# A change to a kernel

A Trainium2 kernel in raw Bass. Each change is traced through the code before it is run; then its result is given, and at the end why.

## The inputs

From the reference program:

~~~python
D_MODEL = 1024
BATCH = 1
SEQ = 256
DEPTH = 1
N_MIXERS = 2
ATT_HEADS = 8
ATT_HEAD_DIM = D_MODEL // ATT_HEADS
MOBA_BLOCK = 256
MOBA_TOPK = 3
MOBA_QUERY_CHUNK = 32
MLSTM_HEADS = 8
MLSTM_DV = D_MODEL // MLSTM_HEADS
MLSTM_DQK = MLSTM_DV // 2
MLSTM_CHUNK = 64
GATE_SOFTCAP = 15.0
D_FF = 4 * D_MODEL
RMS_EPS = 1e-6
N_ATTN_LAYERS = (DEPTH + N_MIXERS - 1) // N_MIXERS
N_MLSTM_LAYERS = DEPTH // N_MIXERS
DEPTH_2 = 2
CHUNK = 64
Q_BLOCK = 128
HEAD_DIM = 64
CONV_WIDTH = D_MODEL // 2
LRU_WIDTH = D_MODEL // 2
CONV_GROUPS = CONV_WIDTH // HEAD_DIM
LRU_HEADS = LRU_WIDTH // HEAD_DIM
SHORT_CONV_K = 3
LRU_CONV_K = 4
RG_C = 8.0
SB_HEADS = D_MODEL // HEAD_DIM
D_FF_2 = ((8 * D_MODEL // 3 + 255) // 256) * 256
N_MOD = 6
EPS = 1e-6
_drawn_inputs = setup_inputs
def setup_inputs(seed=0):
    out = dict(first_inputs(seed))
    for name, value in second_inputs(seed + 1).items():
        if name != "x":
            out[name + "_2"] = value
    return out
def setup_inputs(seed=0):
    import zlib
    import numpy as np
    out = dict(_drawn_inputs(seed))
    spreads = {}
    factors = {'l0_ada_b_2': 2.716,
     'l0_mix_norm_2': 8.0,
     'l0_conv_b_b_2': 64.0,
     'l0_rg_a_w_2': 3.487,
     'l0_rg_a_b_2': 64.0,
     'l0_rg_x_b_2': 64.0,
     'l0_ffn_norm_2': 64.0,
     'l1_ada_b_2': 4.141,
     'l1_mix_norm_2': 64.0,
     'l1_q_norm_2': 64.0,
     'l1_k_norm_2': 64.0,
     'l1_ffn_norm_2': 64.0,
     'l1_w_qkv_2': 2.669,
     'l1_w_out_2': 2.672}
    for name, (base, spread) in spreads.items():
        noise = np.random.default_rng([zlib.crc32(name.encode()), seed]).standard_normal(out[name].shape)
        drawn = base * np.exp(spread * noise) if base else spread * noise
        out[name] = __import__('jax').numpy.asarray(drawn.astype(out[name].dtype))
    for name, factor in factors.items():
        out[name] = (out[name] * factor).astype(out[name].dtype)
    return out
~~~

## The kernel

This version passes the check below. Parts that the changes do not touch are left out, as marked.

~~~python
from contextlib import ExitStack
import concourse.bass as bass
from concourse import mybir
F32 = mybir.dt.float32
F32R = mybir.dt.float32r
ALU = mybir.AluOpType
ACT = mybir.ActivationFunctionType
AX = mybir.AxisListType
P = 128
TOK = 256
NT = TOK // P
D = 1024
KB = D // P
CH = 512
# ... lines 15 to 18 left out
EPS = 1e-6
# ... lines 20 to 23 left out
SB_DH = D // SB_HEADS
# ... lines 25 to 30 left out
NJ_MLP = F_MLP // CH
NJ_SG = F_SG // 256
SC = P + TOK
U_QKV1 = 0
U_WO1 = U_QKV1 + 12
U_MLP = U_WO1 + 4
U_WIN = U_MLP + 4 * NJ_MLP
# ... lines 38 to 43 left out
R_CONV_A, R_CONV_B, R_CONV_BIAS, R_RG_A, R_RG_X, R_LAMBDA, N_ROWS = 0, 3, 7, 8, 9, 10, 11
def steps(text):
    return [(s[0], int(s[1:])) for s in text.split()]
# ... lines 47 to 59 stand in the diff
ADA_ORDER = tuple(range(12)), (0, 1, 2, 3, 4, 5, 8, 9, 6, 7, 10, 11)
QKV_CHUNKS = (0, 2, 1, 3, 4, 5)
# ... lines 62 to 66 left out
def block_program(nc, a, out):
    ctx = ExitStack()
    with ctx:
        def sb(name, shape, dt=F32):
            return ctx.enter_context(nc.sbuf_tensor(name, shape, dt))
        def ps(name, shape):
            return ctx.enter_context(nc.psum_tensor(name, shape, F32))
        def sem(name):
            return ctx.enter_context(nc.semaphore(name))
# ... lines 76 to 82 left out
        xn = sb("xn", [P, NT, D])
# ... lines 84 to 87 left out
        gain = sb("gain", [P, 4, D])
# ... lines 89 to 91 left out
        ones = sb("ones", [P, P])
        neg_dist = sb("neg_dist", [P, SC])
        sb_mask = sb("sb_mask", [P, P])
        cols = sb("cols", [P, LB, 16])
        silu_c = sb("silu_c", [P, KB])
        rg_w = sb("rg_w", [P, 2, LB, P])
        lam = sb("lam", [P, 10, LB])
# ... lines 99 to 104 stand in the diff
        qk_ss = sb("qk_ss", [P, 16])
        qk_rstd = sb("qk_rstd", [P, 16])
        att_max = sb("att_max", [P, 4, 2])
        att_nmax = sb("att_nmax", [P, 4, 2])
# ... lines 109 to 127 left out
        stick_keep, stick_left, stick_new = (gain[:, n, 0:2 * SC] for n in range(3))
# ... lines 129 to 145 left out
        acc = ps("acc", [P, 4, CH])
        ub = ps("ub", [P, 2, CH])
        tp = ps("tp", [P, 2, CH])
        o_bank = [acc[:, b, :] for b in range(4)] + [ub[:, 0, :], ub[:, 1, :], tp[:, 0, :], tp[:, 1, :]]
        def acc_tile(t):
            return acc[:, 2 * t:2 * t + 2, :].rearrange("p b n -> p (b n)")
# ... lines 152 to 160 left out
        def out_pairs(n):
            b = slice(2 * n, 2 * n + 2)
            if n < 2:
# ... lines 164 to 188 stand in the diff
        lo_done = sem("lo_done")
        w_used = sem("w_used")
        half_done = sem("half_done")
        tile0_done = sem("tile0_done")
# ... lines 193 to 198 left out
        ada_out = sem("ada_out")
        ada_gain_done = sem("ada_gain_done")
        consts = sem("consts")
        pool_chain = sem("pool_chain")
        dve_chain = sem("dve_chain")
        act_chain = sem("act_chain")
        cols_T = sem("cols_T")
        cols_done = sem("cols_done")
        lam_exp = sem("lam_exp")
        lam_done = sem("lam_done")
# ... lines 209 to 214 stand in the diff
        xn_done = sem("xn_done")
# ... lines 216 to 218 left out
        x_ready = sem("x_ready")
# ... lines 220 to 240 left out
        z_ready = sem("z_ready")
# ... lines 242 to 247 stand in the diff
        so_ready = sem("so_ready")
# ... lines 249 to 257 left out
        post_scaled = sem("post_scaled")
# ... lines 259 to 287 left out
        gains = [a["norm_mix_pre"][0], a["norm_mix_post"][0], a["norm_ffn_pre"][0], a["norm_ffn_post"][0],
                 a["l0_mix_norm_2"], a["l0_ffn_norm_2"], a["l1_mix_norm_2"], a["l1_ffn_norm_2"]]
        H0 = {"mlp": 0, 0: NJ_MLP, 1: NJ_MLP + NJ_SG}
        C0 = {"qkv1": 0, "win": 4, "qkv2": 5}
        T0 = {"qkv1": 0, "win": 1, "qkv2": 2}
        SG_U = (U_SG0, U_SG1)
        S0 = {0: 0, 1: NJ_SG - 1}
        def parts_to(u, i=None, per=0):
            return plus(2 * u, i, 2 * per)
# ... lines 297 to 300 left out
        def _(sp):
# ... lines 302 to 327 left out
            def load_ada(slot, rb, cols_of, before=None, i=None, per=0):
# ... lines 329 to 332 left out
                sp.dma_start(ada_slot[slot].unsqueeze(1), src).then_inc(ada_loaded[slot], 16)
            def load_mix(n):
                if n >= 6:
                    sp.wait_ge(mix_used, n - 5)
                sp.dma_start(mix_slot[n % 6], ada_w[0][:, n // 2, n % 2 * D:(n % 2 + 1) * D]).then_inc(mix_loaded[n % 6], 16)
            def load_gain(n):
                sp.dma_start(gain[:, n % 4, :], gains[n].partition_broadcast(P)).then_inc(gain_loaded[n], 16)
# ... lines 340 to 347 stand in the diff
            proj_T_half(U_QKV1 + 3, qkv1, QKV_CHUNKS[1] * CH + HALF)
# ... lines 349 to 355 left out
            for dst, src in vectors:
                sp.dma_start(dst, src).then_inc(rows_loaded, 16)
            small = []
# ... lines 359 to 365 stand in the diff
                    small.append((rg_w[q, g, :, q], a[name].rearrange("(b e) i j -> e i b j", e=2)[e]))
            for c in range(2, 6):
                for h in range(2):
                    u, col = U_QKV1 + 2 * c + h, QKV_CHUNKS[c] * CH
# ... lines 370 to 440 left out
            for c in range(6):
# ... lines 442 to 448 stand in the diff
            sp.wait_ge(stored, 16 * len(parts))
        @block.gpsimd
        def _(pool):
            n_chain = [0]
            def chained(ins):
                n_chain[0] += 1
                ins.then_inc(pool_chain, 1)
                pool.wait_ge(pool_chain, n_chain[0])
# ... lines 457 to 461 left out
            n_rstd = [0]
            def row_rstd(tiles=(0, 1)):
                for t in tiles:
                    n_rstd[0] += 1
                    pool.wait_ge(sq_done, n_rstd[0])
# ... lines 467 to 480 stand in the diff
            chained(pool.affine_select(out=ident[:, :], in_=ident[:, :], compare_op=ALU.not_equal, fill=1.0,
# ... lines 482 to 488 stand in the diff
                              allow_small_or_imprecise_dtypes=True))
            chained(pool.memset(sb_mask[:, :], 0.0))
            pool.affine_select(out=sb_mask[:, :], in_=sb_mask[:, :], compare_op=ALU.is_ge, fill=NEG, base=-1,
                               pattern=[[-1, P]], channel_multiplier=1).then_inc(consts, 1)
            for lo, n, q0 in ((0, P, 0), (P, TOK, P)):
                part = neg_dist[:, lo:lo + n]
                pool.affine_select(out=part, in_=part, compare_op=ALU.is_ge, fill=NEG, base=q0,
                                   pattern=[[-1, n]], channel_multiplier=1).then_inc(consts, 1)
# ... lines 497 to 510 stand in the diff
            start_sums(1, 2)
            row_rstd()
            pool.wait_ge(ada_gain_done, 3)
            chained(pool.memset(stick_new, 0.0))
            for last in (P - 1, SC - 1, SC + P - 1):
                pool.memset(stick_new[:, last:last + 1], 1.0).then_inc(new_sticks, 1)
            row_rstd()
        @block.scalar
        def _(act):
            n_chain = [0]
            def chained(ins):
                n_chain[0] += 1
                ins.then_inc(act_chain, 1)
                act.wait_ge(act_chain, n_chain[0])
            def split_hi(u, i=None, per=0):
                if u >= U_END:
                    return
                for v in range(2 * u, 2 * u + (1 if u == 0 else 2)):
                    split_part(v, i, per)
            def split_part(v, i=None, per=0):
                act.wait_ge(w_loaded[v % SLOTS], plus(16 * (v // SLOTS + 1), i, 16 * 2 * per // SLOTS))
                if v >= SLOTS:
                    act.wait_ge(w_used, plus(v - SLOTS + 1, i, 2 * per))
                act.activation(w_hi[:, v % SLOTS, :], w_raw[:, v % SLOTS, :], ACT.Copy).then_inc(hi_done, 1)
# ... lines 535 to 542 stand in the diff
            n_norm = [0]
            def norm(u, layer=None, parts=(0, 0, 0, 0)):
                k = n_norm[0]
# ... lines 546 to 553 stand in the diff
                        act.wait_ge(x_ready, 2 * (k - 1) + t + 1)
# ... lines 555 to 594 stand in the diff
                    if layer and c == 10:
                        act.wait_ge(x_ready, 8)
                    act.wait_ge(ada_sum, 12 * layer + n + 1)
                    dst = mod[:, c * CH:(c + 1) * CH] if c < 10 else gate_ffn[:, (c - 10) * CH:(c - 9) * CH]
                    act.activation(dst, sum_bank(12 * layer + n), ACT.Copy).then_inc(ada_out, 1)
# ... lines 600 to 604 left out
            def copy_features(u, bank, dst, b):
                act.wait_ge(w_used, parts_to(u + 2))
                act.activation(dst[:, b:b + 3:2, :], bank.rearrange("p (b n) -> p b n", n=TOK), ACT.Copy).then_inc(cT_a, 1)
            def copy_T(dst, ct, b, scale=1.0):
                act.wait_ge(cT0, ct + 1)
                act.activation(dst[:, b:b + 2, :], chunk_banks(ct)[:, 0, :].rearrange("p (b n) -> p b n", n=TOK),
                               ACT.Copy, scale=scale).then_inc(cT_a, 1)
# ... lines 612 to 617 stand in the diff
                    split_hi(U_QKV1 + n)
                elif step == "X":
                    act.wait_ge(cols_T, 1)
                    act.activation(cols[:, :, 0:N_ROWS], ub[:, 0, 0:64].rearrange("p (b r) -> p b r", r=16)[:, :, 0:N_ROWS],
                                   ACT.Copy).then_inc(cols_done, 1)
# ... lines 623 to 628 stand in the diff
                elif step == "E" and n < 4:
                    copy_features(U_QKV1 + 2 * n, acc[:, 2 * (n % 2), :], qkT, 4 * QKV_CHUNKS[n])
# ... lines 631 to 634 left out
                elif step == "A":
                    act.wait_ge(s_max, n + 1)
                    r = n % 4
                    for t, lo, w in ((0, 0, P), (1, P, TOK)):
                        act.activation(prob[:, r, lo:lo + w], prob[:, r, lo:lo + w], ACT.Exp, scale=DH ** -0.5,
                                       bias=att_nmax[:, r, t:t + 1], accum_out=att_sum[:, r, t:t + 1]).then_inc(s_exp, 1)
                elif step == "W":
                    act.wait_ge(pT_ready, n + 1)
                    act.activation(probT[:, n, :], tp[:, n % 2, 0:SC], ACT.Copy).then_inc(pT_copied, 1)
# ... lines 644 to 651 stand in the diff
                act.wait_ge(w_used, parts_to(u + 2))
                act.activation(gtok, tp[:, :, :], ACT.Relu).then_inc(act_h, 1)
                split_hi(u + 3)
# ... lines 655 to 683 left out
            def win_norm(u):
                n_norm[0] += 1
                act.wait_ge(half_done, 1)
# ... lines 687 to 707 stand in the diff
            win_norm(U_WIN)
            for step, n in LRU_STEPS:
# ... lines 710 to 734 left out
                elif step == "J":
                    act.wait_ge(lru_p, 1)
                    for b in range(LB):
                        last = act.activation(conv_a[:, b, :], uT[:, 4 + b, :], ACT.Copy,
                                              scale=cols[:, b, R_CONV_A + 2:R_CONV_A + 3])
# ... lines 740 to 813 left out
            for step, n in STICK_STEPS:
# ... lines 815 to 822 left out
                elif step == "N":
                    act.wait_ge(qk_ss_done, n + 1)
                    chained(act.activation(qk_rstd[:, :], qk_ss[:, :], ACT.Ln, scale=1.0 / SB_DH, bias=eps[:, 0:1]))
                    act.activation(qk_rstd[:, :], qk_rstd[:, :], ACT.Exp, scale=-0.5).then_inc(qk_rstd_done, 1)
                    if n == 3:
# ... lines 828 to 839 stand in the diff
                    if n >= 2:
                        act.wait_ge(wT_ready, n - 1)
                    act.activation(stick_w[:, n % 2, :].rearrange("p (h n) -> p h n", h=2), z, ACT.Sigmoid,
                                   scale=SB_DH ** -0.5).then_inc(z_beta, 1)
# ... lines 844 to 853 left out
        def _(dve):
            n_chain = [0]
            def chained(ins):
                n_chain[0] += 1
                ins.then_inc(dve_chain, 1)
                dve.wait_ge(dve_chain, n_chain[0])
            def split_lo(u, i=None, per=0):
                if u >= U_END:
                    return
                for v in range(2 * u, 2 * u + 2):
                    split_part(v, i, per)
            def split_part(v, i=None, per=0):
                if v == 1:
                    dve.wait_ge(hi0_done, 1)
                else:
                    dve.wait_ge(hi_done, hi_count(v, i, per))
                n = v % SLOTS
                dve.tensor_tensor(w_lo[:, n, :], w_raw[:, n, :], w_hi[:, n, :].bitcast(F32),
                                  ALU.subtract).then_inc(lo_done, 1)
# ... lines 873 to 877 left out
            n_norm, n_rstd = [0], [0]
            def norm_scale(t, g):
                chained(dve.tensor_tensor(xn[:, t, :], x[:, t, :], g, ALU.mult))
            def norm_rows(t, g, shift):
                n_rstd[0] += 1
                dve.wait_ge(rstd_done, n_rstd[0])
                src, op, by = (x[:, t, :], ALU.mult, g) if shift is None else (xn[:, t, :], ALU.add, shift)
                for g in range(2):
                    c = slice(g * CH, (g + 1) * CH)
                    dve.scalar_tensor_tensor(xn[:, t, c], src[:, c], rstd[:, t:t + 1], by[:, c], ALU.mult,
                                             op).then_inc(xn_done, 1)
            def norm_lo(t, q):
                k = n_norm[0]
                n_norm[0] += t * q
# ... lines 892 to 956 stand in the diff
                dve.wait_ge(norm_scaled, 2)
                norm_rows(1, g, shift)
                split_part(2 * u + 2)
# ... lines 960 to 967 left out
            def add_gated(t, n=None):
                part = columns(n)
                return dve.tensor_tensor(x[:, t, part], x[:, t, part], xn[:, t, part], ALU.add)
            def gated(t, g, n=None):
# ... lines 972 to 982 stand in the diff
                dve.wait_ge(x_ready, 2 * n + 1)
                norm_scale(0, g)
                dve.wait_ge(w_used, parts_to(u_end))
                gate(1, g_mod)
                norm_rows(0, g, shift)
                add_gated(1).then_inc(x_ready, 1)
# ... lines 989 to 1038 left out
            def ada_gain(layer, c, out):
                dve.wait_ge(ada_out, out)
                g = 4 + 2 * layer + (c == 4)
                dve.wait_ge(gain_loaded[g], 16)
                part = mod[:, c * D:(c + 1) * D]
                dve.scalar_tensor_tensor(part, part, 1.0, gain[:, g % 4, :], ALU.add, ALU.mult).then_inc(ada_gain_done, 1)
# ... lines 1045 to 1050 left out
            def copy_features(u, bank, dst, b):
                dve.wait_ge(w_used, parts_to(u + 2))
                dve.tensor_copy(dst[:, b + 1:b + 4:2, :], bank.rearrange("p (b n) -> p b n", n=TOK)).then_inc(cT_v, 1)
            def copy_T(dst, ct, b, scale=1.0):
                dve.wait_ge(cT1, ct + 1)
                dve.tensor_scalar(dst[:, b + 2:b + 4, :], chunk_banks(ct)[:, 1, :].rearrange("p (b n) -> p b n", n=TOK),
                                  scale, None, ALU.mult).then_inc(cT_v, 1)
# ... lines 1058 to 1071 stand in the diff
                dve.wait_ge(lam_exp, 1)
                e, s, s2, q, m = (lam[:, n, :] for n in (1, 3, 4, 5, 6))
                chained(dve.tensor_scalar(lam[:, 2, :], e, 2.0, None, ALU.add))
# ... lines 1075 to 1125 left out
                    dve.wait_ge(o_hi, n + 1)
                    bank_lo(aT_lo[:, n, :], aT_hi[:, n, :], o_bank[n][:, 0:TOK]).then_inc(o_lo, 1)
# ... lines 1128 to 1134 stand in the diff
                    ada(ada_of(j, t), j // 2 + 1, 1 + t, plus(j, i, 2), before, i, 6, 1)
                else:
# ... lines 1137 to 1183 left out
            with dve.Fori(0, (NJ_MLP - 4) // 2) as i:
                for q in range(2):
# ... lines 1186 to 1194 stand in the diff
                for b in range(LB):
                    ins = dve.tensor_scalar(dst[:, b, :], src[:, b, :], cols[:, b, row + width - 1:row + width],
                                            cols[:, b, bias:bias + 1], ALU.mult, ALU.add)
                chained(ins)
            def conv_taps(dst, src, row, width):
                for s in range(1, width):
                    if s > 1:
                        chained(ins)
                    for b in range(LB):
                        w = cols[:, b, row + width - 1 - s:row + width - s]
                        ins = dve.scalar_tensor_tensor(dst[:, b, s:], src[:, b, :TOK - s], w, dst[:, b, s:],
# ... lines 1206 to 1317 left out
            def qk_norm(c):
# ... lines 1319 to 1321 left out
                if c >= 2:
                    dve.wait_ge(cT1, T0["qkv2"] + c - 1)
                dve.tensor_tensor(dst, src, qk_rstd[:, :].unsqueeze(2).broadcast_to([P, 16, SB_DH]),
                                  ALU.mult).then_inc(chunk_v, 1)
            def stick_mask(p):
# ... lines 1327 to 1338 stand in the diff
            for step, n in STICK_STEPS:
                if step == "L":
                    split_part(2 * U_QKV2 + n)
# ... lines 1342 to 1344 left out
                elif step == "E":
# ... lines 1346 to 1356 stand in the diff
                    bank, hi, lo = out_pairs(n)
# ... lines 1358 to 1361 left out
            dve.wait_ge(ada_out, 24)
            gated_out(5, U_END, gate_ffn)
        @block.tensor
        def _(pe):
# ... lines 1366 to 1421 left out
            def down(u, h, i=None, per=0, first=False, lo_count=0, final=False, operand=(hT_hi, hT_lo)):
                if final:
# ... lines 1424 to 1426 left out
                        down_block(2 * u + k, 2 * h + k, t, n, False, False, lo=False, operand=operand)
# ... lines 1428 to 1440 stand in the diff
                    for n in range(2):
                        for k in range(2):
                            hi(1, n, k)
                            last = lo(1, n, k)
                            if n == 1:
                                last.then_inc(w_used, 1)
# ... lines 1447 to 1449 left out
                for k in range(2):
# ... lines 1451 to 1461 left out
                    else:
                        for t in range(NT):
                            for n in range(2):
                                last = down_block(v, 2 * h + k, t, n, first and k == 0, False, operand=operand)
                    last.then_inc(w_used, 1)
            n_norm = [0]
# ... lines 1468 to 1474 stand in the diff
                                            ident[:, :])
# ... lines 1476 to 1589 left out
            def out_unit(u, order, n, operand=None, lo_count=0, parts=(0, 1)):
                c, h = order[n]
                project(u + n, h, lambda t: acc[:, 2 * t + c, :], first=order[0][1], operand=operand, tile0=n == 3,
                        lo_count=lo_count, parts=parts)
            def chunk_T(ct, before):
# ... lines 1595 to 1598 left out
                for g, done in enumerate((cT0, cT1)):
                    for b in range(2):
                        for t in range(NT):
                            last = pe.transpose(chunk_banks(ct)[:, g, b * TOK + t * P:b * TOK + (t + 1) * P],
# ... lines 1603 to 1608 stand in the diff
                return pe.matmul(ub[:, h % 2, P:SC], q[:, P:TOK], k[:, :], start=True, stop=True)
# ... lines 1610 to 1666 left out
            tp_banks = tp[:, 0, :], tp[:, 1, :]
# ... lines 1668 to 1670 left out
            def ada_sums(layer, n0, n1):
                for n in range(n0, n1):
                    c, m = ADA_ORDER[layer][n], 12 * layer + n
                    if m >= 8:
                        pe.wait_ge(ada_out, m - 1)
                    of = mod_next if layer and c < 4 else mod
                    pe.matmul(sum_bank(m), ones[:, :], of[:, c * CH:(c + 1) * CH], start=True,
# ... lines 1678 to 1686 stand in the diff
                if j == 1:
# ... lines 1688 to 1703 left out
            pe.wait_ge(hT_lo_done, NJ_MLP)
# ... lines 1705 to 1711 stand in the diff
                if step == "U" and 1 < n < 10:
                    c = n // 2
                    if n == 2:
                        pe.wait_ge(ada_out, 8)
                    if c == 2:
                        pe.wait_ge(cT_a, C0["win"] + 1)
# ... lines 1718 to 1723 left out
                elif step == "U" and n >= 10:
# ... lines 1725 to 1729 left out
                    out_unit(U_WOUT0, OUT_HI_FIRST, n - 10, (hT_hi, hT_lo) if n < 12 else None,
                             lo_count=y if n % 2 == 0 else 0)
# ... lines 1732 to 1853 left out
~~~

## The check

Each version is built for the chip and then run in the instruction-level simulator with its race detector on. The run must end, and the outputs must be finite and agree with the reference within bounds. A version can fail by a data race, a semaphore race, a deadlock, NaN or inf, wrong values, a read of memory that it has not written, or a refusal by the build. The simulator fills memory that was never written with NaN and refuses most reads of bytes that still belong to an earlier tile. The race detector takes semaphore waits and drains, with what follows from them, as order. Queue order serves between TensorE's matmuls and transposes, except in the row-tile case below; on another engine it does not order a compute instruction's write after an earlier compute instruction's read, whatever the distance. It also counts as data races, when nothing orders them, two engines on one PSUM bank and 32-partition quadrant, reads included; two matmuls from different row tiles of one tiling mode into one bank and quadrant; and two Pool instructions in which different Q7 cores both read or both write the same 16 partitions, the cores being counted from each operand's start partition. A wait on an engine's compute instruction covers its earlier compute instructions. Most reads of SBUF or PSUM bytes last written under another tensor's name are refused, padding included.

## Change 1, to the kernel above

~~~diff
--- before.py
+++ after.py
@@ -47,13 +47,13 @@
 ATT_STEPS = steps("""L1 U0 H2 L2 U1 H3 E0 L3 U2 H4 T0 L4 U3 H5 L5 E1 X0 G0 G1 U4 H6 L6 Y0 U5 H7 E2 S0 L7 G2 G3 G4 U6 H8 A0 S1 L8
     U7 H9 E3 L9 W0 A1 S2 U8 H10 W1 G5 L10 A2 S3 G6 U9 H11 E4 W2 L11 A3 S4 G7 U10 H12 W3 G8 L12 A4 S5 G9 G10
     U11 E5 A5 W4 S6 V0 V1 V2 V3 S7 W5 H13 L13 A6 A7 G11 G12 U12 W6 W7 V4 V5 V6 V7 H14 L14 G13 U13 H15 L15 G14
-    U14 H16 L16 G15 U15""")
-STICK_STEPS = steps("""H4 L4 H5 L5 Q0 R0 N0 H6 L6 H7 L7 P4 H8 L8 P5 T0 H9 L9 P6 H10 L10 P7 Q1 R1 N1 H11 L11 P8 H12 L12
-    P9 T1 H13 L13 P10 H14 L14 P11 Q2 R2 N2 H15 L15 P12 H16 L16 P13 T2 H17 L17 P14 H18 L18 P15 Q3 R3 N3 H19 L19
-    P16 S0 H20 M0 L20 G0 A0 P17 T3 S1 H21 M1 L21 G1 A1 P18 S2 W0 H22 M2 L22 G2 A2 C0 P19 S3 W1 H23 M3 L23 G3 A3 E4 C1
-    P20 S4 W2 H24 M4 L24 G4 A4 C2 P21 S5 W3 V0 V1 H25 M5 L25 G5 A5 C3 O0 P22 S6 W4 V2 V3 H26 M6 L26 G6 A6 C4 O1
-    P23 S7 W5 E5 H27 M7 L27 G7 A7 C5 P24 W6 H28 L28 C6 P25 W7 V4 V5 C7 O2 H29 L29 P26 V6 V7 O3 H30 L30
-    P27 H31 L31 P28 H32 P29 H33 P30""")
+    G15 U14 H16 L16 U15""")
+STICK_STEPS = steps("""H4 L4 H5 L5 Q0 R0 N0 H6 L6 H7 L7 P4 H8 L8 P5 T0 B0 H9 L9 P6 H10 L10 P7 Q1 R1 N1 H11 L11 P8 H12 L12
+    P9 T1 B1 H13 L13 P10 H14 L14 P11 Q2 R2 N2 H15 L15 P12 H16 L16 P13 T2 B2 H17 L17 P14 H18 L18 P15 Q3 R3 N3 H19
+    P16 S0 M0 L19 G0 H20 A0 P17 T3 S1 M1 H21 D0 L20 G1 A1 P18 W0 S2 M2 D1 B3 H22 C0 G2 L21 A2
+    P19 W1 S3 M3 D2 H23 C1 G3 L22 A3 P20 W2 S4 M4 D3 H24 C2 E4 G4 L23 A4 P21 W3 S5 V0 V1 M5 D4 H25 C3 G5 L24 A5 O0
+    P22 W4 S6 V2 V3 M6 D5 H26 C4 G6 L25 A6 O1 P23 W5 S7 E5 M7 D6 H27 C5 G7 L26 A7 D7 P24 W6 H28 L27 C6
+    P25 W7 L28 V4 V5 C7 O2 H29 L29 P26 V6 V7 O3 H30 L30 P27 H31 L31 P28 H32 P29 H33 P30""")
 LRU_STEPS = steps("""B6 U0 H2 L2 U1 H3 E0 L3 M6 U2 H4 T0 L4 C0 B7 U3 H5 E1 L5 U4 H6 G0 L6 U5 H7 G1 D0 E2 M7
     L7 U6 H8 L8 D1 U7 H9 L9 Q0 E3 P0 U8 H10 Y0 L10 R0 J0 U9 H11 E4 L11 K0 W0 U10 H12 Z0 L12 Z1
     U11 H13 L13 I0 W1 U12 H14 U13""")
@@ -99,6 +99,7 @@
         sums = sb("sums", [P, 2])
         half_sums = sb("half_sums", [P, 4])
         var = sb("var", [P, 2])
+        log_var = sb("log_var", [P, 2])
         rstd = sb("rstd", [P, 2])
         half = sb("half", [P, 1])
         eps = sb("eps", [P, 1])
@@ -164,25 +165,28 @@
                 return acc[:, n, :].rearrange("p (b n) -> p b n", n=TOK), hT_hi[:, b, :], hT_lo[:, b, :]
             return ub[:, n - 2, :].rearrange("p (b n) -> p b n", n=TOK), aT_hi[:, b, :], aT_lo[:, b, :]
         def sum_bank(m):
-            if 4 <= m < 8:
-                return (acc[:, 1, :], ub[:, 0, :], ub[:, 1, :], acc[:, 2, :])[m - 4]
-            return (tp if m in (0, 1, 8, 9, 10, 11) else ub)[:, m % 2, :]
+            if m < 8:
+                return (tp[:, 1, :] if m < 4 else acc[:, 1, :], ub[:, 0, :], ub[:, 1, :], acc[:, 2, :])[m % 4]
+            return (tp if m < 12 else ub)[:, m % 2, :]
         def ada_of(j, t):
             return 3 * (j % 2) + t
         def blocks_in(banks):
             return banks.rearrange("p a (b n) -> p a b n", n=TOK)
         def blocks_of(banks):
             return banks.rearrange("p a (b n) -> p b a n", n=TOK)
-        NORMS_T = 1, 3, 5
+        NORMS_T = 3, 5
         def norm_banks(k, t):
             if k in NORMS_T:
                 return [acc[:, 2 * t, :], acc[:, 2 * t + 1, :]]
+            if k == 1:
+                return [acc[:, 0, :], acc[:, 1, :]]
             if k == 2:
                 return [tp[:, 0, :], tp[:, 1, :]]
             return [ub[:, 0, :], ub[:, 1, :]] if t else [tp[:, 0, :], tp[:, 1, :]]
         x_loaded = [sem("x_loaded0"), sem("x_loaded1")]
         rows_loaded = sem("rows_loaded")
         small_loaded = sem("small_loaded")
+        gain_spread = sem("gain_spread")
         gain_loaded = [sem(f"gain_loaded{n}") for n in range(8)]
         w_loaded = [sem(f"w_loaded{n}") for n in range(SLOTS)]
         hi_done = sem("hi_done")
@@ -209,6 +213,7 @@
         hi0_done = sem("hi0_done")
         sq_done = sem("sq_done")
         sq_half = sem("sq_half")
+        var_done = sem("var_done")
         x_half = sem("x_half")
         norm_scaled = sem("norm_scaled")
         rstd_done = sem("rstd_done")
@@ -242,6 +247,7 @@
         z_masked = sem("z_masked")
         z_keep = sem("z_keep")
         z_beta = sem("z_beta")
+        z_left = sem("z_left")
         z_w = sem("z_w")
         wT_ready = sem("wT_ready")
         wT_copied = sem("wT_copied")
@@ -340,8 +346,8 @@
             def load_x(t):
                 sp.dma_start(x[:, t, :], a["x"][0, t * P:(t + 1) * P, :]).then_inc(x_loaded[t], 16)
             load_x(0)
-            load_gain(0)
             proj_half(U_QKV1, qkv1, 0, 0)
+            sp.wait_ge(x_loaded[0], 16)
             load_x(1)
             proj_half(U_QKV1 + 1, qkv1, 0, 1)
             proj_T_half(U_QKV1 + 2, qkv1, QKV_CHUNKS[1] * CH)
@@ -359,7 +365,7 @@
             for g, name in enumerate(("l1_q_norm_2", "l1_k_norm_2")):
                 for e in range(2):
                     small.append((qk_gain[SB_DH * e:SB_DH * (e + 1), g:g + 1], a[name].rearrange("(p a) -> p a", a=1)))
-            sp.wait_ge(consts, 1)
+            sp.wait_ge(consts, 2)
             for g, name in enumerate(("l0_rg_a_w_2", "l0_rg_x_w_2")):
                 for e in range(2):
                     q = slice(LRU_HEAD * e, LRU_HEAD * (e + 1))
@@ -442,7 +448,7 @@
                 proj(U_QKV2 + 2 * c, qkv2, QKV_CHUNKS[c] * CH)
             project_out(U_WOUT1, w_out1, OUT_LO_FIRST)
             swiglu(1)
-            parts = ((0, slice(0, D)), (1, slice(0, CH)), (1, slice(CH, D)))
+            parts = [(t, slice(c * CH, (c + 1) * CH)) for t in range(NT) for c in range(2)]
             for n, (t, c) in enumerate(parts):
                 sp.wait_ge(x_ready, 11 + n)
                 sp.dma_start(out[0, t * P:(t + 1) * P, c], x[:, t, c]).then_inc(stored, 16)
@@ -467,14 +473,13 @@
                     chained(pool.tensor_scalar(var[:, t:t + 1], sums[:, t:t + 1], 1.0 / D, EPS, ALU.mult, ALU.add))
                     pool.tensor_tensor(rstd[:, t:t + 1], var[:, t:t + 1], half[:, 0:1], ALU.pow).then_inc(rstd_done, 1)
             n_half = [0]
-            def half_rstd(t, a, b):
+            def half_var(t, h):
                 n_half[0] += 1
+                n_rstd[0] += 1
                 pool.wait_ge(sq_half, n_half[0])
-                chained(pool.tensor_scalar(var[:, t:t + 1], half_sums[:, a:a + 1], EPS, None, ALU.add))
-                n_rstd[0] += 1
-                pool.wait_ge(sq_done, n_rstd[0])
-                chained(pool.tensor_tensor(var[:, t:t + 1], half_sums[:, b:b + 1], var[:, t:t + 1], ALU.add))
-                pool.tensor_tensor(rstd[:, t:t + 1], var[:, t:t + 1], half[:, 0:1], ALU.pow).then_inc(rstd_done, 1)
+                pool.tensor_scalar(var[:, t:t + 1], half_sums[:, 2 * t + h:2 * t + h + 1], EPS, None,
+                                   ALU.add).then_inc(var_done, 1)
+            pool.memset(ones[:, :], 1.0).then_inc(consts, 1)
             chained(pool.memset(half[:, :], -0.5))
             pool.memset(eps[:, :], EPS)
             chained(pool.memset(ident[:, :], 0.0))
@@ -482,7 +487,6 @@
                                        base=0, pattern=[[-1, P]], channel_multiplier=1))
             pool.memset(rg_w[:, :, :, :], 0.0).then_inc(consts, 1)
             row_rstd()
-            pool.memset(ones[:, :], 1.0).then_inc(consts, 1)
             chained(pool.iota(neg_dist[:, 0:P], pattern=[[1, P]], base=0, channel_multiplier=-1,
                               allow_small_or_imprecise_dtypes=True))
             chained(pool.iota(neg_dist[:, P:SC], pattern=[[1, TOK]], base=-P, channel_multiplier=-1,
@@ -497,14 +501,17 @@
             for step, n in ATT_STEPS:
                 if step == "E" and n < 3:
                     start_sums(0, n)
-            row_rstd((0, 0, 1, 1))
+            half_var(0, 0)
+            half_var(1, 0)
+            half_var(0, 0)
+            half_var(1, 0)
             pool.wait_ge(o_ready, HEADS)
             pool.wait_ge(mix_used, 16)
             start_sums(1, 0, mod_next)
-            half_rstd(0, 0, 1)
-            half_rstd(0, 0, 1)
-            half_rstd(1, 3, 2)
-            half_rstd(1, 2, 3)
+            half_var(0, 0)
+            half_var(0, 0)
+            half_var(1, 1)
+            half_var(1, 0)
             row_rstd()
             pool.wait_ge(xn_done, 16)
             start_sums(1, 1)
@@ -535,8 +542,17 @@
             def splits(u0, u1):
                 for u in range(u0, u1):
                     split_hi(u)
+            n_sq = [0]
             def row_square(t, src):
+                n_sq[0] += 1
                 act.activation(squares[:, t, :], src, ACT.Square, accum_out=sums[:, t:t + 1]).then_inc(sq_done, 1)
+            def half_rstd(t, h, first):
+                n_sq[0] += 1
+                act.wait_ge(sq_done, n_sq[0])
+                act.wait_ge(var_done, first)
+                chained(act.activation(log_var[:, t:t + 1], half_sums[:, 2 * t + h:2 * t + h + 1], ACT.Ln,
+                                       bias=var[:, t:t + 1]))
+                act.activation(rstd[:, t:t + 1], log_var[:, t:t + 1], ACT.Exp, scale=-0.5).then_inc(rstd_done, 1)
             def half_square(t, h, src, done):
                 act.activation(squares[:, t, h * CH:(h + 1) * CH], src, ACT.Square, scale=D ** -0.5,
                                accum_out=half_sums[:, 2 * t + h:2 * t + h + 1]).then_inc(done, 1)
@@ -546,8 +562,6 @@
                 n_norm[0] += 1
                 ada_parts(layer, parts[0], parts[1])
                 for t in range(NT):
-                    if k == 1 and t == 0:
-                        continue
                     if k == 0:
                         act.wait_ge(x_loaded[t], 16)
                     else:
@@ -555,40 +569,25 @@
                     row_square(t, x[:, t, :])
                     if k == 4:
                         split_part(2 * u + 2 + t)
-                    if t == 0 or k in (2, 4):
+                    if t == 0 or k == 4:
                         ada_parts(layer, parts[1 + t], parts[2 + t])
+                    if t == 0 and k == 0:
+                        split_hi(u)
                     if t == 0 and k in (0, 4):
-                        norm_hi(k, 0, u if k == 0 else None)
-                if k in (2, 3, 5):
+                        norm_hi(k, 0)
+                if k in (3, 5):
                     norm_hi(k, 0)
-                if k in (0, 2):
+                if k == 0:
                     split_hi(u + 1)
                 elif k in (3, 5):
                     split_hi(u + 1)
                     ada_parts(layer, parts[2], parts[3])
                 norm_hi(k, 1)
-            def norm_hi(k, t, u=None):
+            def norm_hi(k, t):
                 for g in range(2):
-                    if u is not None and g == 1:
-                        split_hi(u)
                     act.wait_ge(nT_done, 4 * k + 2 * t + g + 1)
                     act.activation(aT_hi[:, 4 * g:4 * g + 4, t * P:(t + 1) * P],
                                    norm_banks(k, t)[g].rearrange("p (b n) -> p b n", n=P), ACT.Copy).then_inc(n_hi, 1)
-            def post_norm(n, u_end):
-                act.wait_ge(tile0_done, n + 1)
-                row_square(0, acc_tile(0))
-                if n == 0:
-                    split_part(2 * u_end + 2)
-                    act.wait_ge(x_ready, 1)
-                    row_square(0, x[:, 0, :])
-                act.wait_ge(w_used, parts_to(u_end))
-                if n == 0:
-                    act.wait_ge(post_scaled, 1)
-                row_square(1, acc_tile(1))
-                if n == 0:
-                    ada_parts(0, 0, 2)
-                    split_part(2 * u_end + 3)
-                    norm_hi(1, 0)
             def ada_parts(layer, n0, n1):
                 for n in range(n0, n1):
                     c = ADA_ORDER[layer][n]
@@ -612,6 +611,7 @@
             def copy_v(u, n):
                 act.wait_ge(w_used, parts_to(u + 2))
                 act.activation(vtok[:, 0, n * CH:(n + 1) * CH], acc[:, 2 * n, :], ACT.Copy).then_inc(v_a, 1)
+            act.dma_start(gain[0:1, 0, :], gains[0].rearrange("(a n) -> a n", a=1)).then_inc(gain_loaded[0], 16)
             norm(U_QKV1)
             for step, n in ATT_STEPS:
                 if step == "H":
@@ -623,6 +623,7 @@
                     act.activation(silu_c[:, :], ub[:, 0, 64:64 + KB], ACT.Silu).then_inc(cols_done, 1)
                     act.wait_ge(cols_done, 1)
                     chained(act.activation(lam[:, 0, :], cols[:, :, R_LAMBDA], ACT.Abs))
+                    act.preload_act_table_set("natural_log_exp_and_others")
                     act.activation(lam[:, 1, :], lam[:, 0, :], ACT.Exp, scale=-1.0).then_inc(lam_exp, 1)
                 elif step == "E" and n == 0:
                     copy_chunk(U_QKV1, acc[:, 0, :], T0["qkv1"])
@@ -644,8 +645,33 @@
                 elif step == "V":
                     act.wait_ge(o_ready, n + 1)
                     act.activation(aT_hi[:, n, :], o_bank[n][:, 0:TOK], ACT.Copy).then_inc(o_hi, 1)
-            post_norm(0, U_MLP)
-            norm(U_MLP)
+            def mlp_norm(u):
+                n_norm[0] += 1
+                act.wait_ge(w_used, parts_to(u - 1))
+                half_square(0, 0, acc[:, 0, :], sq_half)
+                half_square(1, 0, acc[:, 2, :], sq_half)
+                act.wait_ge(tile0_done, 1)
+                half_square(0, 1, acc[:, 1, :], sq_done)
+                half_rstd(0, 1, 1)
+                split_part(2 * u + 2)
+                act.wait_ge(x_half, 1)
+                half_square(0, 0, x[:, 0, 0:CH], sq_half)
+                act.wait_ge(x_ready, 1)
+                half_square(0, 1, x[:, 0, CH:D], sq_done)
+                half_rstd(0, 1, 3)
+                act.wait_ge(post_scaled, 2)
+                half_square(1, 1, acc[:, 3, :], sq_done)
+                half_rstd(1, 1, 2)
+                norm_hi(1, 0)
+                split_part(2 * u + 3)
+                act.wait_ge(x_half, 2)
+                half_square(1, 0, x[:, 1, 0:CH], sq_half)
+                act.wait_ge(x_ready, 2)
+                half_square(1, 1, x[:, 1, CH:D], sq_done)
+                half_rstd(1, 1, 4)
+                ada_parts(0, 0, 2)
+                norm_hi(1, 1)
+            mlp_norm(U_MLP)
             def mlp_first(u):
                 ada_parts(0, 2, 4)
                 split_hi(u + 2)
@@ -687,21 +713,25 @@
                 half_square(0, 0, acc[:, 0, :], sq_half)
                 act.wait_ge(tile0_done, 2)
                 half_square(0, 1, acc[:, 1, :], sq_done)
-                act.wait_ge(x_half, 1)
+                half_rstd(0, 1, 5)
+                act.wait_ge(x_half, 3)
                 half_square(0, 0, x[:, 0, 0:CH], sq_half)
                 act.wait_ge(x_ready, 3)
                 half_square(0, 1, x[:, 0, CH:D], sq_done)
+                half_rstd(0, 1, 6)
                 split_part(2 * u + 2)
                 act.wait_ge(w_used, parts_to(u))
                 half_square(1, 1, acc[:, 3, :], sq_half)
-                act.wait_ge(post_scaled, 3)
+                act.wait_ge(post_scaled, 4)
                 half_square(1, 0, acc[:, 2, :], sq_done)
+                half_rstd(1, 0, 7)
                 norm_hi(2, 0)
                 split_part(2 * u + 3)
-                act.wait_ge(x_half, 2)
+                act.wait_ge(x_half, 4)
                 half_square(1, 0, x[:, 1, 0:CH], sq_half)
                 act.wait_ge(x_ready, 4)
                 half_square(1, 1, x[:, 1, CH:D], sq_done)
+                half_rstd(1, 1, 8)
                 ada_parts(0, 4, 6)
                 norm_hi(2, 1)
                 ada_parts(0, 6, 8)
@@ -828,12 +858,12 @@
                         act.preload_act_table_set("sigmoid_and_others")
                 elif step == "E":
                     copy_v(U_QKV2 + 2 * n, n - 4)
-                elif step == "T":
+                elif step == "B":
                     copy_T(qkT, T0["qkv2"] + n, 4 * QKV_CHUNKS[n], qk_gain[:, n % 2:n % 2 + 1])
                 elif step == "G":
                     act.wait_ge(z_masked, n + 1)
                     if n >= 1:
-                        act.wait_ge(z_w, n)
+                        act.wait_ge(z_left, n)
                     z = ub[:, :, 0:SC]
                     act.activation(stick_keep.rearrange("p (h n) -> p h n", h=2), z, ACT.Sigmoid,
                                    scale=-SB_DH ** -0.5).then_inc(z_keep, 1)
@@ -892,65 +922,67 @@
                 dve.wait_ge(n_hi, 4 * k + 2 * t + q + 1)
                 part = (slice(None), slice(4 * q, 4 * q + 4), slice(t * P, (t + 1) * P))
                 bank_lo(aT_lo[part], aT_hi[part], norm_banks(k, t)[q].rearrange("p (b n) -> p b n", n=P)).then_inc(n_lo, 1)
-            def post_norm_scale(t, g):
+            half = slice(0, CH), slice(CH, D)
+            def scaled(t, h, g):
+                c = half[h]
+                return dve.tensor_tensor(xn[:, t, c], acc[:, 2 * t + h, :], g[:, c], ALU.mult)
+            def added(t, h):
+                c = half[h]
+                return dve.scalar_tensor_tensor(x[:, t, c], xn[:, t, c], rstd[:, t:t + 1], x[:, t, c], ALU.mult, ALU.add)
+            def gained(t, h, g):
+                c = half[h]
+                return dve.tensor_tensor(xn[:, t, c], x[:, t, c], g[:, c], ALU.mult)
+            def mlp_norm(u, g_post, g):
+                dve.wait_ge(sq_half, 1)
+                scaled(0, 0, g_post)
                 dve.wait_ge(sq_done, n_rstd[0] + 1)
-                chained(dve.tensor_tensor(xn[:, t, :], acc_tile(t), g, ALU.mult))
-            def post_norm_add(t, n):
-                dve.wait_ge(rstd_done, n)
-                dve.scalar_tensor_tensor(x[:, t, :], xn[:, t, :], rstd[:, t:t + 1], x[:, t, :], ALU.mult,
-                                         ALU.add).then_inc(x_ready, 1)
-            def post_norm_plain(u_end, g_post, g):
-                dve.wait_ge(tile0_done, 1)
-                post_norm_scale(0, g_post)
+                scaled(0, 1, g_post).then_inc(post_scaled, 1)
                 n_rstd[0] += 1
-                post_norm_add(0, n_rstd[0])
-                dve.wait_ge(w_used, parts_to(u_end))
-                dve.tensor_tensor(xn[:, 1, :], acc_tile(1), g_post, ALU.mult).then_inc(post_scaled, 1)
+                dve.wait_ge(rstd_done, n_rstd[0])
+                dve.wait_ge(post_scaled, 1)
+                added(0, 0).then_inc(x_half, 1)
+                added(0, 1).then_inc(x_ready, 1)
+                dve.wait_ge(sq_half, 2)
+                scaled(1, 0, g_post)
+                dve.wait_ge(w_used, parts_to(u))
+                scaled(1, 1, g_post).then_inc(post_scaled, 1)
                 dve.wait_ge(x_ready, 1)
                 norm_rows(0, g, None)
                 n_rstd[0] += 1
-                dve.wait_ge(post_scaled, 1)
-                post_norm_add(1, n_rstd[0])
-                split_part(2 * u_end + 2)
+                dve.wait_ge(rstd_done, n_rstd[0])
+                dve.wait_ge(post_scaled, 2)
+                added(1, 0).then_inc(x_half, 1)
+                added(1, 1).then_inc(x_ready, 1)
                 norm_lo(0, 0)
                 norm_lo(0, 1)
+                split_part(2 * u + 2)
                 dve.wait_ge(x_ready, 2)
                 norm_rows(1, g, None)
-                split_part(2 * u_end + 3)
+                split_part(2 * u + 3)
                 norm_lo(1, 0)
                 norm_lo(1, 1)
             def win_norm(u, g_post, g, shift):
-                half = slice(0, CH), slice(CH, D)
-                def scaled(t, h):
-                    c = half[h]
-                    return dve.tensor_tensor(xn[:, t, c], acc[:, 2 * t + h, :], g_post[:, c], ALU.mult)
-                def added(t, h):
-                    c = half[h]
-                    return dve.scalar_tensor_tensor(x[:, t, c], xn[:, t, c], rstd[:, t:t + 1], x[:, t, c], ALU.mult, ALU.add)
-                def gained(t, h):
-                    c = half[h]
-                    return dve.tensor_tensor(xn[:, t, c], x[:, t, c], g[:, c], ALU.mult)
                 def residual(t):
                     n_rstd[0] += 1
                     dve.wait_ge(rstd_done, n_rstd[0])
-                    dve.wait_ge(post_scaled, 2 + 2 * t)
+                    dve.wait_ge(post_scaled, 3 + 2 * t)
                     added(t, 0).then_inc(x_half, 1)
                     added(t, 1).then_inc(x_ready, 1)
-                    dve.wait_ge(x_half, 1 + t)
-                    gained(t, 0)
+                    dve.wait_ge(x_half, 3 + t)
+                    gained(t, 0, g)
                     dve.wait_ge(x_ready, 3 + t)
-                    gained(t, 1).then_inc(norm_scaled, 1)
-                dve.wait_ge(sq_half, 1)
-                scaled(0, 0)
+                    gained(t, 1, g).then_inc(norm_scaled, 1)
+                dve.wait_ge(sq_half, 5)
+                scaled(0, 0, g_post)
                 dve.wait_ge(sq_done, n_rstd[0] + 1)
-                scaled(0, 1).then_inc(post_scaled, 1)
+                scaled(0, 1, g_post).then_inc(post_scaled, 1)
                 residual(0)
                 dve.wait_ge(half_done, 2)
-                scaled(1, 0).then_inc(post_scaled, 1)
+                scaled(1, 0, g_post).then_inc(post_scaled, 1)
                 dve.wait_ge(norm_scaled, 1)
                 norm_rows(0, g, shift)
-                dve.wait_ge(sq_half, 3)
-                scaled(1, 1).then_inc(post_scaled, 1)
+                dve.wait_ge(sq_half, 7)
+                scaled(1, 1, g_post).then_inc(post_scaled, 1)
                 norm_lo(0, 0)
                 residual(1)
                 norm_lo(0, 1)
@@ -972,11 +1004,14 @@
                 gate(t, g, n)
                 return add_gated(t, n)
             def gated_out(n, u_end, g_mod):
+                dve.wait_ge(half_done, n)
+                gated(0, g_mod, 0).then_inc(x_ready, 1)
                 dve.wait_ge(tile0_done, n + 1)
-                gated(0, g_mod).then_inc(x_ready, 1)
+                gated(0, g_mod, 1).then_inc(x_ready, 1)
+                dve.wait_ge(half_done, n + 1)
+                gated(1, g_mod, 0).then_inc(x_ready, 1)
                 dve.wait_ge(w_used, parts_to(u_end))
-                for c in range(2):
-                    gated(1, g_mod, c).then_inc(x_ready, 1)
+                gated(1, g_mod, 1).then_inc(x_ready, 1)
             def gated_norm(n, u_end, g_mod, g, shift):
                 dve.wait_ge(tile0_done, n + 1)
                 gated(0, g_mod).then_inc(x_ready, 1)
@@ -1058,14 +1093,18 @@
             def copy_v(u, n):
                 dve.wait_ge(w_used, parts_to(u + 2))
                 dve.tensor_copy(vtok[:, 1, n * CH:(n + 1) * CH], acc[:, 2 * n + 1, :]).then_inc(v_v, 1)
-            dve.wait_ge(gain_loaded[0], 16)
             for t in range(NT):
-                dve.wait_ge(x_loaded[t], 16)
-                norm_rows(t, gain[:, 0, :], None)
+                n_rstd[0] += 1
+                dve.wait_ge(rstd_done, n_rstd[0])
+                for c in range(2):
+                    dve.wait_ge(gain_spread, c + 1)
+                    dve.scalar_tensor_tensor(xn[:, t, c * CH:(c + 1) * CH], x[:, t, c * CH:(c + 1) * CH], rstd[:, t:t + 1],
+                                             acc[:, 2 + c, :], ALU.mult, ALU.mult).then_inc(xn_done, 1)
                 if t == 0:
+                    split_part(0)
                     dve.wait_ge(w_loaded[1], 16)
                     dve.tensor_copy(w_hi[:, 1, :], w_raw[:, 1, :]).then_inc(hi0_done, 1)
-                    split_lo(U_QKV1)
+                    split_part(1)
                 norm_lo(t, 0)
                 norm_lo(t, 1)
             def lambda_columns():
@@ -1128,7 +1167,7 @@
             dve.wait_ge(gain_loaded[1], 16)
             dve.wait_ge(gain_loaded[2], 16)
             dve.wait_ge(mix_used, 16)
-            post_norm_plain(U_MLP, gain[:, 1, :], gain[:, 2, :])
+            mlp_norm(U_MLP, gain[:, 1, :], gain[:, 2, :])
             def ada_third(j, t, i=None):
                 before = 3 * j - 2 + t if j > 1 else max(2 * j + t - 1, 0)
                 if t < 2:
@@ -1186,9 +1225,10 @@
                     mlp_slice(U_MLP + 6 + 4 * q, 2 + q, i)
             for j in range(NJ_MLP - 2, NJ_MLP):
                 mlp_slice(U_MLP + 4 * j - 2, j)
-            split_lo(U_WIN)
+            split_part(2 * U_WIN)
+            ada_gain(0, 1, 4)
+            split_part(2 * U_WIN + 1)
             dve.wait_ge(gain_loaded[3], 16)
-            ada_gain(0, 1, 4)
             dve.wait_ge(ada_gain_done, 1)
             win_norm(U_WIN, gain[:, 3, :], G_M, SH_M)
             def conv_last(dst, src, row, width, bias):
@@ -1327,12 +1367,17 @@
                 dve.wait_ge(z_ready, p + 1)
                 diag = ub[:, :, :].rearrange("p a (b n) -> p (a b) n", n=TOK)[:, :, 0:P]
                 dve.tensor_tensor(diag, diag, sb_mask[:, :].unsqueeze(1).broadcast_to([P, 4, P]), ALU.add).then_inc(z_masked, 1)
+            def stick_left_of(p):
+                n = 2 * SC - 1
+                if p >= 1:
+                    dve.wait_ge(z_w, p)
+                dve.wait_ge(z_keep, p + 1)
+                dve.tensor_tensor_scan(stick_left[:, 0:n][:, ::-1], stick_keep[:, 1:n + 1][:, ::-1],
+                                       stick_new[:, 0:n][:, ::-1], 1.0, ALU.mult, ALU.max).then_inc(z_left, 1)
             def stick_weights(p):
                 n = 2 * SC - 1
                 w = stick_w[:, p % 2, :]
-                dve.wait_ge(z_keep, p + 1)
-                chained(dve.tensor_tensor_scan(stick_left[:, 0:n][:, ::-1], stick_keep[:, 1:n + 1][:, ::-1],
-                                               stick_new[:, 0:n][:, ::-1], 1.0, ALU.mult, ALU.max))
+                dve.wait_ge(z_left, p + 1)
                 dve.wait_ge(z_beta, p + 1)
                 dve.tensor_tensor(w[:, 0:n], w[:, 0:n], stick_left[:, 0:n], ALU.mult).then_inc(z_w, 1)
             dve.wait_ge(new_sticks, 3)
@@ -1346,11 +1391,13 @@
                     copy_v(U_QKV2 + 2 * n, n - 4)
                 elif step == "N":
                     qk_norm(n)
-                elif step == "T":
+                elif step == "B":
                     copy_T(qkT, T0["qkv2"] + n, 4 * QKV_CHUNKS[n], qk_gain[:, n % 2:n % 2 + 1])
                 elif step == "M":
                     stick_mask(n)
                 elif step == "A":
+                    stick_left_of(n)
+                elif step == "D":
                     stick_weights(n)
                 elif step == "O":
                     dve.wait_ge(so_hi, n + 1)
@@ -1428,13 +1475,13 @@
                     def lo(t, n, k):
                         return pe.matmul(acc[:, 2 * t + n, :], operand[1][:, 2 * h + k, t * P:(t + 1) * P],
                                          w_hi[:, (2 * u + k) % SLOTS, n * CH:(n + 1) * CH], start=False, stop=k == 1)
-                    for n, k in ((0, 0), (0, 1), (1, 0))[:3 if lo_count else 2]:
+                    for n, k in ((0, 0), (0, 1)):
                         hi(0, n, k)
                     if lo_count:
                         pe.wait_ge(hT_lo_done, lo_count)
                     lo(0, 0, 0)
                     lo(0, 0, 1).then_inc(half_done, 1)
-                    for k in range(1 if lo_count else 0, 2):
+                    for k in range(2):
                         hi(0, 1, k)
                     lo(0, 1, 0)
                     lo(0, 1, 1).then_inc(tile0_done, 1)
@@ -1468,7 +1515,7 @@
             def norm_T(k, t):
                 for g, bank in enumerate(norm_banks(k, t)):
                     pe.wait_ge(xn_done, 4 * k + 2 * t + g + 1)
-                    if k == 2 and t == 1:
+                    if k in (1, 2) and t == 1:
                         pe.wait_ge(n_lo, 4 * k + g + 1)
                     for b in range(4):
                         last = pe.transpose(bank[:, b * P:(b + 1) * P], xn[:, t, (4 * g + b) * P:(4 * g + b + 1) * P],
@@ -1603,6 +1650,11 @@
                                                 tokbuf[:, par, t, (2 * g + b) * P:(2 * g + b + 1) * P], ident[:, :])
                     last.then_inc(done, 1)
             pe.wait_ge(consts, 1)
+            pe.wait_ge(gain_loaded[0], 16)
+            for n in range(2):
+                pe.matmul(acc[:, 2 + n, :], ones[0:1, :], gain[0:1, 0, n * CH:(n + 1) * CH], start=True,
+                          stop=True).then_inc(gain_spread, 1)
+            pe.wait_ge(consts, 2)
             first_unit(U_QKV1, (acc[:, 0, :], acc[:, 1, :]))
             def scores(h, q, k):
                 pe.matmul(ub[:, h % 2, 0:P], q[:, 0:P], k[:, 0:P], start=True, stop=True)
@@ -1678,9 +1730,8 @@
                               stop=True).then_inc(ada_sum, 1)
             pe.wait_ge(consts, 2)
             pe.wait_ge(mix_used, 16)
-            ada_sums(0, 0, 4)
-            pe.wait_ge(ada_out, 2)
-            entry(U_MLP, tp_banks)
+            ada_sums(0, 0, 3)
+            entry(U_MLP, tp_banks, before_T1=lambda: ada_sums(0, 3, 4), tile1_out=1)
             pe.wait_ge(ada_out, 4)
             def mlp_slice(j, i=None):
                 u = U_MLP + 4 * j - 2
@@ -1705,7 +1756,7 @@
             down(U_WIN - 2, 0, operand=last_h)
             down(U_WIN - 1, 1, final=True, operand=last_h)
             pe.wait_ge(ada_used, 22)
-            pe.wait_ge(post_scaled, 2)
+            pe.wait_ge(post_scaled, 3)
             ada_sums(0, 4, 7)
             entry(U_WIN, (acc[:, 0, :], acc[:, 1, :]), before_T1=lambda: ada_sums(0, 7, 8), tile1_out=5)
             for step, n in LRU_STEPS:
~~~

### Trace

1. Hunks in order.
- Step lists: `G15` goes before `U14`. STICK gains `B` (feature copy) and `D` (weights), and `M` moves.
- New `log_var` (8 bytes a partition).
- `sum_bank(0..3)` becomes tp1, ub0, ub1, acc2. `norm_banks(1)` becomes acc0/acc1 for both tiles.
- New semaphores `gain_spread`, `var_done`, `z_left`.
- SP: no `load_gain(0)`, a wait on `x_loaded[0]`, `consts` 2, four output parts.
- Pool: `half_var` replaces the rstd work for norms 1 and 2; `ones` memset moves first.
- ACT: `half_rstd` (Ln, Exp), `mlp_norm`, the row DMA of gain 0, waits in `win_norm`, `z_left`.
- DVE: `mlp_norm`, shared helpers, four-part `gated_out`, first norm from PSUM, scan split from weights.
- PE: gain spread, reordered final `down`, `norm_T` wait for k=1, new entry to the MLP.

2. Gain spread. ACT's DMA fills `gain[0:1, 0, :]`, and PE waits `consts` 1 (the `ones` memset, now first) and `gain_loaded[0]` 16. It multiplies `ones[0:1, :]` by that row into acc2, acc3: K=1, N=512, one bank each. Only partition 0 is read, so unloaded rows do not matter. DVE waits `gain_spread` 1, then 2; its in0 is SBUF and in1 PSUM, one PSUM tensor. While PE writes acc3, DVE reads acc2: different banks. `first_unit` takes acc0/acc1, and later users of acc2/acc3 follow norm_T, which waits `xn_done`.

3. Does `consts` keep its meaning? `ones` is now 1, `rg_w` 2, the reverse of before. `ident` precedes `rg_w` through chained waits. SP's load into `rg_w` now waits 2, and PE waits 2 before `first_unit`. Consistent.

4. First norm. The removed x waits on DVE follow from `rstd_done`: Pool waits `sq_done`, ACT waits `x_loaded[t]`. `split_part(0)` needs `hi_done` from `split_hi(0)`, which ACT now issues before `norm_hi(0, 0)` and which needs only a load. `split_part(1)` needs `hi0_done`, incremented on the line before. No cycle.

5. Statistics for norm 1, by count. `sq_done` stands at 2. ACT: `sq_half` 1 (acc0), 2 (acc2), `sq_done` 3 (acc1). Pool's first `half_var(0,0)` gives `var_done` 1, and ACT computes Ln(half_sums[1] + var[0]), chained, then Exp: `rstd_done` 3. Next x tile 0: `sq_half` 3, `sq_done` 4, `var_done` 3, `rstd_done` 4. Tile 1: `sq_done` 5 with `var_done` 2, `rstd_done` 5; then 6 with `var_done` 4. DVE expects 3, 4 (norm_rows), 5, 6. They match.

6. Is `var[:, 0]` overwritten while ACT reads it? The third `half_var` waits `sq_half` 3, issued after the chained Ln finished. `half_sums[0]` is rewritten after ACT waited `var_done` 1. Old `rstd[:, 0]` readers finish before `x_ready` 1, which ACT awaited before the second half_rstd. Tile 1 has the same shape through `x_ready` 2.

7. Norm 2: Pool takes halves (0,0), (0,0), (1,1), (1,0); ACT takes (0,1), (0,1), (1,0), (1,1). Each pair is complementary, and firsts 5, 6, 7, 8 match Pool's order. `sq_done` ends at 10; Pool's `n_rstd` is 2+8, so the next row_rstd waits 11. `rstd_done` passes from Pool to ACT and back, but each change of owner lies behind waits: ACT's norm-1 work follows DVE's use of Pool's count, and Pool's next one follows ACT's later squares after `x_ready`. No increments race.

8. Banks in mlp_norm. ACT reads acc0 and acc2 after `parts_to(u - 1)`, so the last output unit may still run. Is it confined to acc1/acc3? `out_unit` writes `acc[:, 2 * t + c, :]`; the order tuples are left out, so this rests on the last c being 1. Nothing printed contradicts it. DVE reads acc0 after `sq_half` 1, acc2 after 2, acc1 after `sq_done` 3. acc3 goes the other way: DVE after `w_used`, ACT after `post_scaled` 2. No two engines share a bank.

9. `post_scaled`: norm 1 makes 1, 2; norm 2 makes 3 (0,1), 4 (1,0), 5 (1,1). DVE waits 3 and 5, ACT 4, PE 3. `x_half`: 1, 2, then 3, 4. `sq_half` 5 and 7 in DVE's win_norm are acc0 and acc3. All agree.

10. MLP entry. ada_sums 0..2 write tp1, ub0, ub1, after ACT and DVE copied the o banks out. Tile 0 transposes go to acc0/acc1 behind `xn_done`, which follows DVE's and ACT's reads. Tile 1 reuses them after `n_lo` 5 and 6. Sum 3 enters acc2 from `before_T1`; DVE's acc2 read precedes norm_rows(0) and ACT's precedes `sq_half` 2, so the tile-0 transpose covers both. tp1 is drained at `ada_out` 1, which `tile1_out=1` names just as 5 names acc1 for WIN. ACT's `ada_parts(0, 0, 2)` needs only sums issued before the entry, so nothing circles.

11. gated_out. Final downs give `half_done` 2, 4, 6, so 5 and 6 are acc0 and acc2 of the last one. `tile0_done` 6 and `w_used` close acc1 and acc3. `x_ready` goes 11 to 14, as SP's `11 + n`. The reordered `down` still issues every hi and lo exactly once.

12. Stick slots. ACT's G1 overwrites `stick_keep` after `z_left` 1, the scan's end. A1 overwrites `stick_left` after `z_w` 1, D0's read. D0 waits `z_left` 1 and `z_beta` 1. G2 writes `stick_w[0]` after `wT_ready` 1. In the list: S0 M0 G0 A0 S1 M1 D0 G1 A1 W0 S2 M2 D1; middle W3 S5 M5 D4 C3 G5 A5; last S7 M7 D6 G7 A7 D7, W7 after C6. Every wait points backwards. P17 has L17, P18 has L18; H order against P is unchanged around H25 to H28.

13. B3 is delayed past W0, S2, M2, D1. If its banks were tp or ub, W0 or S2 on PE would have to wait for B3, while DVE's M2 ahead of B3 waits S2: a cycle. `chunk_banks` is left out. If they are the acc pair idle until P20, B3 stands before P20 and S4, the first to need chunk 3. The printed lines do not show an overlap, and B0 to B2 stay directly behind T0 to T2.

14. `G15` before `U14`: U14 needs weights and operands prepared earlier, nothing after G15. `ada_gain(0, 1, 4)` between the splits waits `ada_out` 4, long met; its gain load's guard is left out. ACT's Ln and Exp share the set preloaded before; the Trainium skill names `natural_log_exp_and_others` as holding both.

15. Weighing: no printed count or bank disagrees. The riskiest printed access is the early acc0/acc2 square, closed by `act.wait_ge(w_used, parts_to(u - 1))` given c=1 last; the main doubt is B3's banks, whose failure would be a deadlock if PE waits for B3 there, and a data race on the bank if it does not. The forecast is a pass.

Verdict before the run: it passes the check (chance of passing: 80 in 100).

### Result

The version passed the check. It also gave the right result on a Trainium2 chip.

## Why change 1 passed

A near version failed with a data race:

~~~text
RaceCondition: Single-core race (core 0)
READ(var) without proper synchronization with prior op WRITE(var) which is Pool instruction #30, but this READ is only synchronized with Pool instructions through #29.
Prior Instruction I-910 :  PL TensorScalarPtr wait:S[sq_half]>=3 out=[dt.float32@var_set:[[2, 128], [1, 1]]] in=[dt.float32@half_sums_set:[[4, 128], [1, 1]], 0.000001] op0=AluOpType.add reverse0=False op1=AluOpType.bypass reverse1=False apply_transpose=False is_tensor_scalar_addr=False is_scalar_tensor_tensor=False is_tensor_tensor_scan=False negate_second_output=False  update:S[var_done]++1
[cut]
~~~

From that version to this one (the hunks that bear on the fault; 5 others are left out):

~~~diff
--- before.py
+++ after.py
@@ -543,13 +543,12 @@
                 for u in range(u0, u1):
                     split_hi(u)
-            n_sq, n_var = [0], [0]
+            n_sq = [0]
             def row_square(t, src):
                 n_sq[0] += 1
                 act.activation(squares[:, t, :], src, ACT.Square, accum_out=sums[:, t:t + 1]).then_inc(sq_done, 1)
-            def half_rstd(t, h):
+            def half_rstd(t, h, first):
                 n_sq[0] += 1
-                n_var[0] += 1
                 act.wait_ge(sq_done, n_sq[0])
-                act.wait_ge(var_done, n_var[0])
+                act.wait_ge(var_done, first)
                 chained(act.activation(log_var[:, t:t + 1], half_sums[:, 2 * t + h:2 * t + h + 1], ACT.Ln,
                                        bias=var[:, t:t + 1]))
@@ -660,8 +659,8 @@
                 act.wait_ge(x_ready, 1)
                 half_square(0, 1, x[:, 0, CH:D], sq_done)
-                half_rstd(0, 1)
+                half_rstd(0, 1, 3)
                 act.wait_ge(post_scaled, 2)
                 half_square(1, 1, acc[:, 3, :], sq_done)
-                half_rstd(1, 1)
+                half_rstd(1, 1, 2)
                 norm_hi(1, 0)
                 split_part(2 * u + 3)
~~~

Each `half_rstd` must take the `var` column that Pool has just written for the same tile, and the two engines issue in different orders. For the MLP norm Pool runs `half_var(0, 0)`, `half_var(1, 0)`, `half_var(0, 0)`, `half_var(1, 0)`, so `var_done` 1 to 4 mean tiles 0, 1, 0, 1. ACT asks for tiles 0, 0, 1, 1. Explicit values 1, 3, 2, 4 in `act.wait_ge(var_done, first)` name the right write.

The near version counted ACT's own calls (`n_var`). Its second call, for tile 0, waited for only 2, while the column it needed came from Pool's third `half_var`. The message fits: the prior op waits `sq_half>=3`, increments `var_done`, and the read is synchronized one Pool instruction short. That ACT's second Ln is the reader is likely, since the cut message does not print it. A stale `var` there would give a wrong `rstd`; its numeric result was not run.

The third call waited for 3 where 2 suffices, which is harmless. In the win norm both orders are 0, 0, 1, 1, so 5 to 8 equal the running count.

Deciding rule, from the check and the message: a wait covers an engine's instructions only up to the increment it names.

The trace in hindsight. Step 5 decided it: it paired each `half_rstd` with Pool's order, "`var_done` 3, `rstd_done` 4" and "`sq_done` 5 with `var_done` 2"; step 6 closed the overwrite of `var`, and step 7 did the win norm. Recounted, after the win norm `sq_done` stands at 10, `sq_half` at 8, `post_scaled` at 5; the row squares of the later norms then raise `sq_done` further. Step 8 rested on the left-out order tuples, step 13 guessed at `chunk_banks`, and step 11's `half_done` counts need left-out lines. The pass settles in the simulator that B3 does not deadlock and that the early acc0 and acc2 squares race with nothing; the chip run gave the right result.

To carry over. When a statistic is split between two engines that visit the tiles in different orders, list the producer's increments by tile and check that each consumer waits for its own tile's number, not for a running count of its own calls.
